# A change to a kernel

A Trainium2 kernel in Tile for eight cores. Each change is traced through the code before it is run; then its result is given, and at the end why.

## The inputs

From the reference program:

~~~python
D_MODEL = 1024
BATCH = 1
SEQ = 128
DEPTH = 1
DEC_BATCH = 1
DEC_SEQ = 512
PAST_LEN = 256
GRID_W = 64
POS_BASE = 10000.0
EPS = 1e-6
HG_HEADS = 4
HG_DK = 128
HG_DV = 128
HG_WIDTH = HG_HEADS * HG_DV
HG_CHUNK = 16
SG_GROUPS = 4
SG_WIDTH = 512
SG_GROUP_DIM = SG_WIDTH // SG_GROUPS
SG_CHUNK = 128
POOL_WINDOWS = (2, 4, 8, 16)
POOL_WIDTH = 512
POOL_GROUP_DIM = POOL_WIDTH // len(POOL_WINDOWS)
N_BRANCH = 3
IN_COLS = 5 * HG_WIDTH + 2 * SG_WIDTH + POOL_WIDTH + N_BRANCH * D_MODEL
D_FF = 2816
CONV_WIDTH = 3
N_MOD = 6
kernel_name = "hybrid_hgrn2_sgmlp_pool_diffusion_step"
_drawn_inputs = setup_float32
def setup_float32(seed: int = 0) -> dict:
    key = jax.random.key(0)
    ks = jax.random.split(key, 32)
    f32 = jnp.float32
    nrm = lambda k, shape, s: jax.random.normal(k, shape, f32) * s
    D = D_MODEL
    return {
        'x_prompt': nrm(ks[0], (BATCH, SEQ, D), 1.0),
        'x_sample': nrm(ks[1], (DEC_BATCH, DEC_SEQ, D), 1.0),
        'c': nrm(ks[2], (DEC_BATCH, D), 1.0),
        'state_hgrn': nrm(ks[3], (DEC_BATCH, DEPTH, 2, HG_HEADS, HG_DK, HG_DV), 0.5),
        'c_ctx': nrm(ks[4], (D,), 1.0),
        'norm_mix': 1.0 + nrm(ks[5], (DEPTH, D), 0.05),
        'norm_ffn': 1.0 + nrm(ks[6], (DEPTH, D), 0.05),
        'w_ada': nrm(ks[7], (DEPTH, D, N_MOD * D), 0.5 * D ** -0.5),
        'b_ada': nrm(ks[8], (DEPTH, N_MOD * D), 0.02),
        'w_in': nrm(ks[9], (DEPTH, D, IN_COLS), D ** -0.5),
        'lb_logits': nrm(ks[10], (DEPTH, 2, HG_WIDTH), 0.5),
        'hg_norm': 1.0 + nrm(ks[11], (DEPTH, HG_DV), 0.05),
        'w_branch_hg': nrm(ks[12], (DEPTH, HG_WIDTH, D), HG_WIDTH ** -0.5),
        'w_branch_sg': nrm(ks[13], (DEPTH, SG_WIDTH, D), SG_WIDTH ** -0.5),
        'w_branch_pool': nrm(ks[14], (DEPTH, POOL_WIDTH, D), POOL_WIDTH ** -0.5),
        'w_out': nrm(ks[15], (DEPTH, D, D), D ** -0.5),
        'sg_norm': 1.0 + nrm(ks[16], (DEPTH, SG_WIDTH), 0.05),
        'sg_w': nrm(ks[17], (DEPTH, SG_GROUPS, SG_CHUNK, SG_CHUNK), SG_CHUNK ** -0.5),
        'sg_b': 1.0 + nrm(ks[18], (DEPTH, SG_GROUPS, SG_CHUNK), 0.1),
        'pool_w': nrm(ks[19], (DEPTH, len(POOL_WINDOWS), POOL_GROUP_DIM, POOL_GROUP_DIM), POOL_GROUP_DIM ** -0.5),
        'pool_scale': 1.0 + nrm(ks[20], (DEPTH, POOL_WIDTH), 0.1),
        'ffn_up': nrm(ks[21], (DEPTH, D, 2 * D_FF), D ** -0.5),
        'ffn_conv_w': nrm(ks[22], (DEPTH, CONV_WIDTH, 2 * D_FF), CONV_WIDTH ** -0.5),
        'ffn_conv_b': nrm(ks[23], (DEPTH, 2 * D_FF), 0.02),
        'ffn_down': nrm(ks[24], (DEPTH, D_FF, D), D_FF ** -0.5),
        'final_norm': 1.0 + nrm(ks[25], (D,), 0.05),
    }
def setup_float32(seed=0):
    import zlib
    import numpy as np
    out = dict(_drawn_inputs(seed))
    spreads = {}
    factors = {'state_hgrn': 25.202,
     'norm_ffn': 4.078,
     'hg_norm': 8.0,
     'sg_norm': 8.0,
     'sg_b': 5.271,
     'pool_scale': 4.014,
     'ffn_conv_b': 8.0}
    for name, (base, spread) in spreads.items():
        noise = np.random.default_rng([zlib.crc32(name.encode()), seed]).standard_normal(out[name].shape)
        drawn = base * np.exp(spread * noise) if base else spread * noise
        out[name] = __import__('jax').numpy.asarray(drawn.astype(out[name].dtype))
    for name, factor in factors.items():
        out[name] = (out[name] * factor).astype(out[name].dtype)
    return out
def setup_inputs():
    return {k: jnp.asarray(v).astype(jnp.bfloat16) for k, v in setup_float32(0).items()}
~~~

## The kernel

This version passes the check below. Parts that the changes do not touch are left out, as marked.

~~~python
import numpy as np
import ml_dtypes
import concourse.bass as bass
from concourse import mybir
F32 = mybir.dt.float32
BF = mybir.dt.bfloat16
U16 = mybir.dt.uint16
AF = mybir.ActivationFunctionType
ALU = mybir.AluOpType
G8 = [list(range(8))]
D = 1024
EPS = 1e-6
NLEV = 7
def input_shard_spec():
    return {}
def _consts():
    bf = ml_dtypes.bfloat16
    t = np.arange(128)
    s_, t_ = np.meshgrid(t, t, indexing="ij")
    T = np.zeros((NLEV + 2, 128, 128), np.float32)
    M = np.zeros((6, 128, 32), np.uint16)
    for lv in range(NLEV):
        B = 128 >> lv
        m = (t_ // B) * B + B // 2 - 1
        right = (t_ % B) >= B // 2
        T[lv] = np.where(right, (s_ > m) & (s_ <= t_), (s_ > t_) & (s_ <= m))
    T[NLEV] = s_ <= t_
    T[NLEV + 1] = s_ > t_
    u, v = np.meshgrid(np.arange(32), np.arange(32), indexing="ij")
    for n, B in enumerate((32, 16, 8, 4, 2)):
        M[n] = np.tile((u // B == v // B) & (u % B < B // 2) & (v % B >= B // 2), (4, 1))
    M[5] = np.tile(u == v, (4, 1))
# ... lines 33 to 43 left out
        def full(n):
            a = np.zeros((n, n), np.float32)
            for q in range(n):
                lo, hi = max(q - w // 2, 0), min(q + w // 2, n)
                a[lo:hi, q] = 1.0 / (hi - lo)
                a[q, q] -= 1.0
            return a
# ... lines 51 to 59 left out
        per.append(np.concatenate(cols, axis=1))
    return np.stack(per).astype(np.uint16), pos
def kernel(tc, ins, outs):
# ... lines 63 to 67 left out
    sp = nc.sync.partition_id()
    vp = nc.vector.partition_id()
    V, A, P, T = nc.vector, nc.scalar, nc.gpsimd, nc.tensor
    NT, NM = (NLEV + 2) * 128, 6 * 32
    SET6 = "natural_log_exp_and_others"
    def dep(a, b, sync=False):
        tc.add_manual_dep(a.ins, b.ins.name, mybir.DependencyInfo(
            mybir.DependencyClass.Sync if sync else mybir.DependencyClass.NoSync, mybir.DependencyReason.DATA),
            reason="order")
    last = {}
    def load(out, in_, after=None, eng=None):
        eng = eng or nc.sync
        i = eng.dma_start(out=out, in_=in_)
        if id(eng) in last:
            dep(i, last[id(eng)])
        last[id(eng)] = i
        if after is not None:
            dep(i, after, True)
        return i
    import contextlib
    st = contextlib.ExitStack()
    with st:
        cp = st.enter_context(tc.sbuf_pool(name="const", bufs=1))
        wp = st.enter_context(tc.sbuf_pool(name="wts", bufs=1))
        wk = st.enter_context(tc.sbuf_pool(name="work", bufs=1))
# ... lines 93 to 96 left out
        xo = p0.tile([80, D], BF, name="xo")
        pos_t = p0.tile([80, D], BF, name="pos_t")
        rowsA = cp.tile([16, 128], BF, name="rowsA")
        idt = cp.tile([128, 128], BF, name="idt")
# ... lines 101 to 107 left out
        pre6 = A.preload_act_table_set(SET6)
        dep(pre6, last[id(nc.scalar)])
        wada_v = ins["w_ada"][0].rearrange("(k p) c -> p k c", p=128)
        wadaA = wp.tile([128, 8, 256], BF, name="wadaA")
        load(wadaA[:], wada_v[:, :, bass.ds(sp * 256, 256)])
        badaA = cp.tile([1, 256], BF, name="badaA")
        load(badaA[:], ins["b_ada"][:, bass.ds(sp * 256, 256)])
        rows = cp.tile([64, 128], BF, name="rows")
        RO = {}
# ... lines 117 to 123 left out
        NR = r0
        win = ins["w_in"][0].rearrange("(k p) c -> p k c", p=128)
        wf = wp.tile([128, 8, 128], BF, name="wf")
        wq = wp.tile([128, 8, 128], BF, name="wq")
        wi = wp.tile([128, 8, 320], BF, name="wi")
        wg = wp.tile([128, 8, 512], BF, name="wg")
# ... lines 130 to 132 left out
        CA = cp.tile([128, NT + NM + 128 + 768], U16, name="CA")
# ... lines 134 to 139 left out
        ones = cp.tile([128, 128], BF, name="ones")
        V.memset(ones[:], 1.0)
        eps = cp.tile([128, 1], F32, name="eps")
        V.memset(eps[:], EPS)
        def gather(src, dst, pat="R p f -> S p R f"):
            with tc.collective(replica_groups=G8, shared_outs=[dst], sems=1) as cc:
                inc = cc.remote_dma_broadcast_einops(dst, src, remote_sem=cc.sems[0], repeat=pat)
                cc.wait_inc(cc.sems[0], inc, acquire=[dst])
        def a2a(src, dst, pat="R p S f -> S p R f"):
            with tc.collective(replica_groups=G8, shared_outs=[dst], sems=1) as cc:
                inc = cc.remote_dma_broadcast_einops(dst, src, remote_sem=cc.sems[0], rearrange=pat)
                cc.wait_inc(cc.sems[0], inc, acquire=[dst])
        def bc(ap, n):
            return ap.unsqueeze(2).to_broadcast([ap.shape[0], ap.shape[1], n])
        vec = cp.tile([128, 64], F32, name="vec")
        hT_own = None
        xT = wk.tile([128, 8, 80], F32, name="xT")
        hT = wk.tile([128, 8, 640], BF, name="hT", tag="hT")
        cw = cp.tile([128, 6, 4], F32, name="cw")
        wsT = cp.tile([128, 128], BF, name="wsT")
        bcol = cp.tile([128, 1], F32, name="bcol")
        modA = wk.tile([128, 2, 8, 2], F32, name="modA")
        modB = wk.tile([128, 4, 8, 2], F32, name="modB")
        sc = wk.tile([128, 8, 2], BF, name="sc")
        A1 = wk.tile([128, 8, 2], F32, name="A1")
        xf = wk.tile([80, D], BF, name="xf")
        xgr = [p0.tile([128, 8, 328 - 8 * h], BF, name=f"xg{h}") for h in range(2)]
        xgs = [t[:, :, 0:320].rearrange("p r (k t) -> p r k t", k=4) for t in xgr]
        xhTs = [wk.tile([128, 328 - 8 * h], BF, name=f"xhT{h}") for h in range(2)]
        with tc.psum_pool(name="ps0", bufs=1) as ps0:
            pr = ps0.tile([128, 16], BF, name="pr")
            T.transpose(pr[:], rowsA[:], idt[:16, :16])
            vc = wk.tile([128, 16], F32, name="vc")
            ivc = V.tensor_copy(vc[:], pr[:])
            ec = wk.tile([128, 16], F32, name="ec")
# ... lines 175 to 183 left out
            sq = p0.tile([80, D], BF, name="sq")
            ss = wk.tile([80, 1], F32, name="ss")
# ... lines 186 to 189 left out
            xh = p0.tile([80, D], BF, name="xh")
            pm = ps0.tile([128, 2, 2], F32, name="pm")
# ... lines 192 to 198 left out
            for h in range(2):
                V.tensor_scalar(xh[:, h * 512:h * 512 + 512], xf[:, h * 512:h * 512 + 512], ss[:], None, op0=ALU.mult)
                px = ps0.tile([128, 4, 80], BF, name=f"px{h}")
# ... lines 202 to 205 left out
            pv = ps0.tile([128, 64], BF, name="pv")
            i_ = T.transpose(pv[:, :NR], rows[:NR, :], idt[:NR, :NR])
            dep(i_, ipx)
            wt0 = ps0.tile([128, 512], F32, name="wt0")
# ... lines 210 to 229 left out
            s0 = cp.tile([128, 128], BF, name="s0")
# ... lines 231 to 236 left out
            wadaB = wp.tile([128, 8, 512], BF, name="wadaB")
            sgw = cp.tile([128, 128], BF, name="sgw")
            load(sgw[:], ins["sg_w"][0][bass.ds(hs, 1), :, :].rearrange("a t s -> t (a s)"))
            rows2 = cp.tile([1, 128], BF, name="rows2")
            load(rows2[:], ins["sg_b"][0][bass.ds(hs, 1), :])
            vgain = cp.tile([128, 64], BF, name="vgain")
            load(vgain[:], ins["sg_norm"][0][bass.ds(sp * 64, 64)].partition_broadcast(128))
            crows = cp.tile([4, 704], BF, name="crows")
# ... lines 245 to 250 left out
        p2 = s2.enter_context(tc.sbuf_pool(name="p2", bufs=1, reuse_waits="tile"))
        o_snd = wk.tile([128, 8, 80], BF, name="o_snd")
        o_rcv = wk.tile([128, 8, 80], BF, name="o_rcv")
        sg_snd = wk.tile([64, 8, 80], BF, name="sg_snd")
        sg_rcv = wk.tile([64, 8, 80], BF, name="sg_rcv")
        pz_snd = wk.tile([128, 8, 2, 80], BF, name="pz_snd")
        pz_rcv = wk.tile([128, 8, 2, 80], BF, name="pz_rcv")
        P.memset(pz_snd[64:128, :, 1, :], 0.0)
        g_snd = wk.tile([128, 3, 8, 80], BF, name="g_snd")
        thg = wk.tile([128, 3, 8, 80], BF, name="thg")
        hgate = wk.tile([128, 4, 80], F32, name="hgate")
        merged = wk.tile([128, 8, 80], BF, name="merged")
        A2 = wk.tile([128, 8, 2], F32, name="A2")
        wsg = wb.tile([64, 8, D], BF, name="wsg")
        wpl = wb.tile([64, 8, 128], BF, name="wpl")
        wbp = wb.tile([128, 4, D], BF, name="wbp")
        wbh = wb.tile([128, 4, D], BF, name="wbh")
        wo = wb.tile([128, 8, D], BF, name="wo")
        wu = wp.tile([128, 8, 2, 352], BF, name="wu")
        wd = wp.tile([128, 3, D], BF, name="wd")
        with tc.psum_pool(name="psX", bufs=1) as psX, tc.psum_pool(name="psB", bufs=2) as psB:
            zf = psX.tile([128, 5, 128], F32, name="zf", tag="x")
            zqs = psB.tile([128, 512], F32, name="zqs", tag="w")
            zqp = psB.tile([128, 128], F32, name="zqp", tag="w")
# ... lines 275 to 286 left out
            eq = p2.tile([128, 640], F32, name="eq")
# ... lines 288 to 290 left out
            e = p2.tile([128, 5, 128], F32, name="e")
# ... lines 292 to 295 left out
            L = p2.tile([128, 5, 128], F32, name="L")
            A.activation(L[:], e[:], AF.Ln, bias=1.0)
            Lb = p2.tile([128, 5, 128], BF, name="Lb")
            iLb = V.tensor_copy(Lb[:], L[:])
            f = p2.tile([128, 5, 128], F32, name="f")
            A.activation(f[:], L[:], AF.Exp, scale=-1.0)
            ktok = p2.tile([128, 5, 128], BF, name="ktok")
            V.tensor_tensor(ktok[:], e[:], f[:], op=ALU.mult)
            A.activation(eq[:], eq[:], AF.Exp, scale=-1.0)
            PM = p2.tile([128, 2, 640], BF, name="PM")
            q1 = vp % 2
            def slot(e_, lo, hi):
                return PM[:, bass.ds(e_, 1), lo:hi].rearrange("p a t -> p (a t)")
            for src, lo, hi in ((zqs, 0, 512), (zqp, 512, 640)):
                V.scalar_tensor_tensor(slot(1 - q1, lo, hi), src[:], float(128 ** -0.5), eq[:, lo:hi], op0=ALU.mult, op1=ALU.mult)
            pk = psB.tile([128, 5, 128], BF, name="pk", tag="w")
# ... lines 312 to 314 left out
            Eall = p2.tile([128, NLEV + 1, 640], BF, name="Eall")
            Ev = []
            for l0, l1 in ((0, 4), (4, 8)):
                Dp = psB.tile([128, 4, 128], F32, name="Dp", tag="d")
# ... lines 319 to 324 left out
            Wc = p2.tile([128, 5, 32], BF, name="Wc")
            V.memset(Wc[:], 0.0)
            def blocks(dst, g0, g1):
                for j in range(5):
                    for b in range(4):
                        c0 = j * 128 + b * 32
                        T.matmul(dst[b * 32:b * 32 + 32, j, :], lhsT=g0[:, c0:c0 + 32], rhs=g1[:, c0:c0 + 32], start=True, stop=True)
            X = psX.tile([128, 5, 128], F32, name="X", tag="x")
            for lv in range(NLEV):
                B = 128 >> lv
                Dp = psB.tile([128, 4, 128], F32, name="Dp", tag="d")
                for j in range(4):
                    T.matmul(Dp[:, j, :], lhsT=Lb[:, j, :], rhs=Tt[:, lv, :], start=True, stop=True)
                E = Eall[:, lv, :]
# ... lines 339 to 349 left out
                else:
                    W = psB.tile([128, 5, 32], F32, name="W", tag="w")
                    blocks(W, Gt, Gt)
                    V.copy_predicated(Wc[:], Mt[:, lv - 2, :].unsqueeze(1).to_broadcast([128, 5, 32]), W[:])
                if lv == 1:
                    Dp = psB.tile([128, 4, 128], F32, name="Dp", tag="d")
                    for j in range(4):
                        T.matmul(Dp[:, j, :], lhsT=Tt[:, NLEV + 1, :], rhs=Lb[:, j, :], start=True, stop=True)
                    kend = p2.tile([128, 5, 128], BF, name="kend")
                    A.activation(Eall[:, NLEV, 0:512], Dp[:].rearrange("p j t -> p (j t)"), AF.Exp, scale=-1.0)
                    V.tensor_tensor(kend[:].rearrange("p j t -> p (j t)"), Eall[:, NLEV, :], ktok[:].rearrange("p j t -> p (j t)"), op=ALU.mult)
                    pdc = psB.tile([128, 5, 2], F32, name="pdc", tag="w")
                    for j in range(5):
                        T.matmul(pdc[:, j, :], lhsT=Lb[:, j, :], rhs=ones[:, 0:2], start=True, stop=True)
                    dec = p2.tile([128, 10], F32, name="dec")
                    A.activation(dec[:], pdc[:].rearrange("p j s -> p (j s)"), AF.Exp, scale=-1.0)
                if lv == 4:
                    Dp = psB.tile([128, 4, 128], F32, name="Dp", tag="d")
                    for j in range(4):
                        T.matmul(Dp[:, j, :], lhsT=Lb[:, j, :], rhs=Tt[:, NLEV, :], start=True, stop=True)
                    qpre = p2.tile([128, 4, 128], BF, name="qpre")
                    A.activation(qpre[:], Dp[:], AF.Exp, scale=-1.0)
                    V.tensor_tensor(qpre[:].rearrange("p j t -> p (j t)"), qpre[:].rearrange("p j t -> p (j t)"), slot(1 - q1, 0, 512), op=ALU.mult)
                if lv == 2:
                    W = psB.tile([128, 5, 32], F32, name="W", tag="w")
                    blocks(W, PM[:, 0, :], PM[:, 1, :])
                    V.copy_predicated(Wc[:], Mt[:, 5, :].unsqueeze(1).to_broadcast([128, 5, 32]), W[:])
                    Ssb = p2.tile([128, 5, 128], BF, name="Ssb")
# ... lines 378 to 380 left out
            itok = p2.tile([128, 5, 128], BF, name="itok")
            ztok = p2.tile([128, 5, 192], BF, name="ztok")
            for j0, j1 in ((0, 4), (4, 5)):
                zi = psB.tile([128, 4, 128], F32, name="zi", tag="f")
# ... lines 385 to 388 left out
            for j0, j1 in ((0, 2), (2, 4), (4, 5)):
                zi = psB.tile([128, 2, 192], F32, name="zu", tag="f")
# ... lines 391 to 394 left out
            U = psB.tile([128, 4, 128], F32, name="U", tag="d")
            for j in range(4):
                T.matmul(U[:, j, :], lhsT=kend[:, j, :], rhs=itok[:, j, :], start=True, stop=True)
            Up = psB.tile([128, 128], F32, name="Up", tag="w")
            iU = T.matmul(Up[:], lhsT=kend[:, 4, :], rhs=itok[:, 4, :], start=True, stop=True)
            Sall = p2.tile([128, 4, 128], F32, name="Sall")
            tp = [q1 * 3, q1 + 1, 2 - q1, q1 * (-3) + 3]
            def dsl(t, e_):
                return t[:, bass.ds(e_, 1), :].rearrange("p a v -> p (a v)")
# ... lines 404 to 408 left out
            Sb = p2.tile([128, 4, 128], BF, name="Sb")
            V.tensor_copy(Sb[:], Sall[:])
            oT = psX.tile([128, 5, 128], F32, name="oT", tag="x")
# ... lines 412 to 416 left out
            sfin = wk.tile([128, 128], BF, name="sfin")
            V.tensor_copy(sfin[:], Up[:])
            uv = p2.tile([128, 5, 128], BF, name="uv")
# ... lines 420 to 423 left out
            vsq = p2.tile([128, 5, 64], F32, name="vsq")
            V.tensor_tensor(vsq[:], uv[:, :, 64:128], uv[:, :, 64:128], op=ALU.mult)
            vss = p2.tile([128, 5], F32, name="vss")
            V.tensor_reduce(vss[:], vsq[:], axis=mybir.AxisListType.X, op=ALU.add)
            vssa = p2.tile([128, 8, 5], F32, name="vssa")
            gather(vss[:], vssa[:])
            a2a(o_snd[:], o_rcv[:])
            pws = psB.tile([128, 128], BF, name="pws", tag="w")
            T.transpose(pws[:], sgw[:], idt[:])
            V.tensor_copy(wsT[:], pws[:])
            pb = psB.tile([128, 2], F32, name="pb", tag="w")
            T.matmul(pb[:], lhsT=rows2[:], rhs=ones[0:1, 0:2], start=True, stop=True)
            V.tensor_copy(bcol[:], pb[:, 0:1])
            ppl = psX.tile([64, 5, 128], F32, name="ppl", tag="x")
# ... lines 438 to 445 left out
            V.tensor_copy(pz_snd[0:64, :, 1, :].rearrange("p r (j i) -> p j r i", j=5), ppl[:].rearrange("p j (r i) -> p j r i", r=8))
            px2 = psB.tile([128, 8, 80], BF, name="px2", tag="w")
# ... lines 448 to 452 left out
            sp_o, mins = {}, []
            def gate_matmul(m):
                pe_, dv_, ac_ = {3: (None, None, None), 2: (None, "vr", "vre"), 0: ("psg", "sg", "vre"), 1: (None, "sg", "vre")}[m]
                zs = psB.tile([128, 512], F32, name="zs", tag="d")
                zp = psB.tile([128, 128], F32, name="zp", tag="f")
                for k in range(8):
                    lw = wg[:, k, m * 128:(m + 1) * 128]
                    T.matmul(zs[:], lhsT=lw, rhs=hT[:, k, 0:512], start=k == 0, stop=k == 7)
                    i_ = T.matmul(zp[:], lhsT=lw, rhs=hT[:, k, 512:640], start=k == 0, stop=k == 7)
                    if pe_ and k == 7:
                        dep(i_, sp_o[pe_])
                tg = p2.tile([128, 640], F32, name="tg", bufs=2)
                i_ = A.activation(tg[:, 0:512], zs[:], AF.Exp, scale=-1.0)
                dep(i_, pre6)
                if ac_:
                    dep(i_, sp_o[ac_])
                i_ = A.activation(tg[:, 512:640], zp[:], AF.Exp, scale=-1.0)
                dep(i_, pre6)
                tgs.append(i_)
                i_ = V.tensor_scalar(tg[:], tg[:], float(2.0 ** 60), None, op0=ALU.min)
                mins.append(i_)
                if dv_:
                    dep(i_, sp_o[dv_])
                A.activation(tg[:], tg[:], AF.Ln, bias=1.0)
                return zs, zp, tg
            def spread(t):
                return (t[:, 0:512].rearrange("p (j r i) -> p j r i", j=4, r=8), t[:, 512:640].rearrange("p (r i) -> p r i", r=8))
            tgs = []
            zs, zp, tg = gate_matmul(3)
            A.activation(tg[:], tg[:], AF.Exp, scale=-1.0)
            tv, tpv = spread(tg)
            V.tensor_tensor(pz_snd[:, :, 0, 0:64].rearrange("p r (j i) -> p j r i", j=4), tv,
                            zs[:].rearrange("p (j r i) -> p j r i", j=4, r=8), op=ALU.mult)
            ipz = V.tensor_tensor(pz_snd[:, :, 0, 64:80], tpv, zp[:].rearrange("p (r i) -> p r i", r=8), op=ALU.mult)
            a2a(pz_snd[:].rearrange("p r m t -> p r (m t)"), pz_rcv[:].rearrange("p r m t -> p r (m t)"))
            def spatial():
                vr = p2.tile([128, 5], F32, name="vr")
                sp_o["vr"] = V.tensor_reduce(vr[:], vssa[:].rearrange("p r j -> p j r"), axis=mybir.AxisListType.X, op=ALU.add)
                i0 = A.activation(vr[:], vr[:], AF.Ln, scale=1.0 / 512, bias=eps[:])
                dep(i0, pre6)
                sp_o["vre"] = A.activation(vr[:], vr[:], AF.Exp, scale=-0.5)
                vn = p2.tile([128, 5, 64], BF, name="vn")
                for j in range(5):
                    V.scalar_tensor_tensor(vn[:, j, :], uv[:, j, 64:128], vr[:, j:j + 1], vgain[:], op0=ALU.mult, op1=ALU.mult)
                pmx = psB.tile([128, 320], F32, name="pmx", tag="w")
                T.matmul(pmx[:], lhsT=wsT[:], rhs=vn[:].rearrange("p j c -> p (j c)"), start=True, stop=True)
                osg = p2.tile([128, 5, 64], BF, name="osg")
                V.scalar_tensor_tensor(osg[:], pmx[:].rearrange("p (j c) -> p j c", j=5), bcol[:], uv[:, :, 0:64], op0=ALU.add, op1=ALU.mult)
                psg = psB.tile([64, 5, 128], BF, name="psg", tag="w")
                for j in range(5):
                    sp_o["psg"] = T.transpose(psg[:, j, :], osg[:, j, :], idt[:])
                sp_o["sg"] = V.tensor_copy(sg_snd[:].rearrange("p r (j i) -> p j r i", j=5), psg[:].rearrange("p j (r i) -> p j r i", r=8))
                a2a(sg_snd[:], sg_rcv[:])
            spatial()
            for m in (2, 0, 1):
                zs, zp, tg = gate_matmul(m)
                tv, tpv = spread(tg)
                A.activation(g_snd[:, m, :, 0:64].rearrange("p r (j i) -> p j r i", j=4), tv, AF.Exp, scale=-1.0)
                A.activation(g_snd[:, m, :, 64:80], tpv, AF.Exp, scale=-1.0)
                a2a(g_snd[:, m], thg[:, m])
            hh = wk.tile([128, 1], F32, name="hh")
            V.tensor_copy(hh[:], vec[:, RO["hgn"]:RO["hgn"] + 1])
            V.tensor_scalar(hgate[:], pz_rcv[:].rearrange("p (h e) m t -> p h e m t", e=2)[:, :, 0, 0, :], hh[:], None, op0=ALU.mult)
            load(wpl[:], ins["pool_w"][0].rearrange("g (a c) d -> c (g a) d", c=64), after=Ev[0])
            wov = ins["w_out"][0].rearrange("(r c) d -> c r d", c=128)
            wbpv = ins["w_branch_pool"][0].rearrange("(r c) d -> c r d", c=128)
            wbhv = ins["w_branch_hg"][0].rearrange("(r c) d -> c r d", c=128)
            wsgv = ins["w_branch_sg"][0].rearrange("(r c) d -> c r d", c=64)
            load(wbp[:], wbpv, after=Ev[0])
            load(wbh[:], wbhv, after=Ev[2])
            load(wsg[:, 0:4, :], wsgv[:, 0:4, :], after=Ev[4])
            load(wsg[:, 4:8, :], wsgv[:, 4:8, :], after=Ev[6])
            badaB = cp.tile([1, 512], BF, name="badaB")
            load(badaB[:], ins["b_ada"][:, bass.ds(sp * 512 + 2048, 512)])
            for q in range(2):
                load(wadaB[:, q * 4:q * 4 + 4, :], wada_v[:, q * 4:q * 4 + 4, bass.ds(sp * 512 + 2048, 512)], after=(ipz, mins[1])[q])
            for q in range(2):
                load(wo[:, q * 2:q * 2 + 2, :], wov[:, q * 2:q * 2 + 2, :], after=(sp_o["sg"], mins[3])[q])
        s2.close()
        s3 = contextlib.ExitStack()
        p3 = s3.enter_context(tc.sbuf_pool(name="p3", bufs=1, reuse_waits="tile"))
        CH = ((0, 48), (48, 80))
        x1c = [wk.tile([128, 8, hi - lo], F32, name=f"x1{n}") for n, (lo, hi) in enumerate(((0, 49), (48, 80)))]
        h2c = [wk.tile([128, 8, hi - lo], BF, name=f"h2o{n}") for n, (lo, hi) in enumerate(((0, 49), (48, 80)))]
        h2g = [wk.tile([128, 8, 8, hi - lo], BF, name=f"h2g{n}") for n, (lo, hi) in enumerate(((0, 49), (48, 80)))]
        with tc.psum_pool(name="psC", bufs=2) as psC:
            pp1 = psC.tile([128, 4, 80], F32, name="pp1", tag="s")
            for g in range(4):
                for a in range(2):
                    T.matmul(pp1[:, g, :], lhsT=wpl[:, 2 * g + a, :], rhs=pz_rcv[0:64, 2 * g + a, 1, :], start=a == 0, stop=a == 1)
            pool_o = p3.tile([128, 4, 80], BF, name="pool_o")
            i_ = V.tensor_tensor(pool_o[:], pp1[:], bc(vec[:, RO["psc"]:RO["psc"] + 4], 80), op=ALU.mult)
            macc = p3.tile([128, 2, 320], BF, name="macc")
            def branch(gi, kt, lhs, rhs):
                pb_ = psC.tile([128, 2, 512], F32, name="pb_", tag="big", bufs=3)
                for b in range(2):
                    for m in range(4):
                        for k in range(kt):
                            M_ = b * 4 + m
                            T.matmul(pb_[:, b, m * 80:(m + 1) * 80], lhsT=lhs(k, M_), rhs=rhs(k), start=k == 0, stop=k == kt - 1)
                th = thg[:, gi].rearrange("p (b m) t -> p b (m t)", b=2)
                return pb_[:, :, 0:320], th
            pbp, th = branch(2, 4, lambda k, m: wbp[:, k, m * 128:(m + 1) * 128], lambda k: pool_o[:, k, :])
            paces = [V.tensor_tensor(macc[:], th, pbp, op=ALU.mult)]
            osum = p3.tile([128, 4, 80], F32, name="osum")
            ov = o_rcv[:].rearrange("p (h e) t -> p h e t", e=2)
            V.tensor_tensor(osum[:], ov[:, :, 0, :], ov[:, :, 1, :], op=ALU.add)
            osq = p3.tile([128, 320], BF, name="osq")
            A.activation(osq[:], osum[:].rearrange("p h t -> p (h t)"), AF.Square)
            pss = psC.tile([128, 320], F32, name="pss", tag="s")
            T.matmul(pss[:], lhsT=ones[:], rhs=osq[:], start=True, stop=True)
            ors = p3.tile([128, 320], F32, name="ors")
            A.activation(ors[:], pss[:], AF.Ln, scale=1.0 / 128, bias=eps[:])
            A.activation(ors[:], ors[:], AF.Exp, scale=-0.5)
            V.tensor_tensor(osum[:], osum[:], hgate[:], op=ALU.mult)
            on = p3.tile([128, 4, 80], BF, name="on")
            i_ = V.tensor_tensor(on[:].rearrange("p h t -> p (h t)"), osum[:].rearrange("p h t -> p (h t)"), ors[:], op=ALU.mult)
            for q in (2, 3):
                load(wo[:, q * 2:q * 2 + 2, :], wov[:, q * 2:q * 2 + 2, :], after=i_)
            pbh, th = branch(0, 4, lambda k, m: wbh[:, k, m * 128:(m + 1) * 128], lambda k: on[:, k, :])
            mt = p3.tile([128, 2, 320], BF, name="mt")
            paces.append(V.tensor_tensor(mt[:], th, pbh, op=ALU.mult))
            V.tensor_tensor(macc[:], macc[:], mt[:], op=ALU.add)
            pbs, th = branch(1, 8, lambda k, m: wsg[:, k, m * 128:(m + 1) * 128], lambda k: sg_rcv[:, k, :])
            V.tensor_tensor(mt[:], th, pbs, op=ALU.mult)
            V.tensor_tensor(merged[:].rearrange("p (b m) t -> p b (m t)", b=2), macc[:], mt[:], op=ALU.add)
            wuv = ins["ffn_up"][0].rearrange("(k p) (a c) -> p k a c", p=128, a=2)
            for q in range(2):
                for a in range(2):
                    load(wu[:, q * 4:q * 4 + 4, a, :], wuv[:, q * 4:q * 4 + 4, a, bass.ds(sp * 352, 352)], after=paces[q])
            pmB = psC.tile([128, 4, 2], F32, name="pmB", tag="s")
            for m in range(4):
                for k in range(8):
                    T.matmul(pmB[:, m, :], lhsT=wadaB[:, k, m * 128:m * 128 + 128], rhs=sc[:, k, :], start=k == 0, stop=False)
                T.matmul(pmB[:, m, :], lhsT=badaB[:, m * 128:m * 128 + 128], rhs=ones[0:1, 0:2], start=False, stop=True)
            modB_own = wk.tile([128, 8], F32, name="modB_own")
# ... lines 589 to 591 left out
            pc = psC.tile([128, 6, 4], BF, name="pc", tag="s")
            for a in range(2):
                for m in range(3):
                    w = 128 if m < 2 else 96
                    T.transpose(pc[:w, a * 3 + m, :], crows[:, a * 352 + m * 128:a * 352 + m * 128 + w], idt[:4, :4])
# ... lines 597 to 599 left out
            po = [psC.tile([128, 4, 80], F32, name=f"po{b}", tag="s") for b in range(2)]
# ... lines 601 to 604 left out
            for n, (lo, hi) in enumerate(((0, 49), (48, 80))):
                x1, h2o, w = x1c[n], h2c[n], hi - lo
                parts = [(lo, min(hi, 64), 1)] + ([(64, hi, 0)] if hi > 64 else [])
                sq_ = p3.tile([128, 8, w], BF, name=f"sqa{n}")
                xn = p3.tile([128, 8, w], F32, name=f"xn{n}")
# ... lines 610 to 618 left out
                p_ = psC.tile([128, w], F32, name=f"pa{n}", tag="s")
                for k in range(8):
                    laststat = T.matmul(p_[:], lhsT=ones[:], rhs=sq_[:, k, :], start=k == 0, stop=k == 7)
                r_ = p3.tile([128, w], F32, name=f"ra{n}")
                A.activation(r_[:], p_[:], AF.Ln, scale=1.0 / D, bias=eps[:])
# ... lines 624 to 628 left out
        sall = wk.tile([128, 8, 128], BF, name="sall")
# ... lines 630 to 633 left out
        UW = (385, 258)
        h2n = [lt.tile([128, 8, UW[n]], BF, name=f"h2n{n}") for n in range(2)]
# ... lines 636 to 649 left out
        acts = [[lt.tile([128, (384, 257)[n]], BF, name=f"act{n}{m}") for m in range(3)] for n in range(2)]
        y_snd = [lt.tile([128, 8, 8, hi - lo], BF, name=f"ysnd{n}") for n, (lo, hi) in enumerate(CH)]
        y_rcv = [lt.tile([128, 8, 8, hi - lo], BF, name=f"yrcv{n}") for n, (lo, hi) in enumerate(CH)]
        fos = [lt.tile([hi - lo, D], BF, name=f"fo{n}") for n, (lo, hi) in enumerate(CH)]
        falls = [lt.tile([hi - lo, 8, D], BF, name=f"fall{n}") for n, (lo, hi) in enumerate(CH)]
        with tc.psum_pool(name="psD", bufs=2) as psD, tc.psum_pool(name="psE", bufs=1) as psE:
            def up(n):
                for m in range(3):
                    w = 128 if m < 2 else 96
                    cvs = []
                    for a in range(2):
                        U = psD.tile([128, UW[n]], F32, name="U", tag=f"u{a}")
# ... lines 662 to 672 left out
                        L_ = (384, 257)[n]
                        ci = a * 3 + m
                        cv = lt.tile([128, L_], F32, name=f"cv{a}{n}", bufs=2)
                        cb = lt.tile([128, L_], BF if a else F32, name=f"cb{a}{n}", bufs=2)
# ... lines 677 to 685 left out
                    sl = lt.tile([128, (384, 257)[n]], BF, name=f"sl{n}", bufs=2)
# ... lines 687 to 689 left out
            def down(n, m0, m1):
                for M_ in range(m0, m1):
                    y = psD.tile([128, 384], F32, name="y", tag="y" if n == 0 else ("y", "u0", "u1")[M_ % 3], **({"bufs": 3} if n == 0 or M_ % 3 == 0 else {}))
# ... lines 693 to 711 left out
            def total(n):
                lo, hi = CH[n]
                w = hi - lo
                y2 = psE.tile([128, 8, w], F32, name=f"y2{n}", tag="y2")
                for r in range(8):
                    pe_last[n] = T.matmul(y2[:].rearrange("p m t -> p (m t)"), lhsT=idt[:], rhs=y_rcv[n][:, r].rearrange("p m t -> p (m t)"),
                             start=r == 0, stop=r == 7)
                return y2
            def final(n, y2):
                lo, hi = CH[n]
                w = hi - lo
                x2 = lt.tile([128, 8, w], F32, name=f"x2{n}")
                V.tensor_tensor(x2[:], y2[:], x1c[n][:, :, 0:w], op=ALU.add)
                xb2 = lt.tile([128, 8, w], BF, name=f"xb2{n}")
                V.tensor_tensor(xb2[:], x2[:], bc(vec[:, RO["fin"]:RO["fin"] + 8], w), op=ALU.mult)
                sq_ = lt.tile([128, 8, w], BF, name=f"sqf{n}")
                A.activation(sq_[:], x2[:], AF.Square)
                p_ = psD.tile([w, 1], F32, name=f"pq{n}", tag="y", bufs=3)
                for k in range(8):
                    ipq = T.matmul(p_[:], lhsT=sq_[:, k, :], rhs=ones[:, 0:1], start=k == 0, stop=k == 7)
                pf = psE.tile([w, D], BF, name=f"pf{n}", tag="y2")
# ... lines 733 to 735 left out
                r3 = lt.tile([w, 1], F32, name=f"r3{n}")
# ... lines 737 to 749 left out
            wtile = psE.tile([128, 512], F32, name="wtile", tag="y2")
# ... lines 751 to 770 left out
~~~

## The check

Each version is built for the chip and then run in the instruction-level simulator with its race detector on. The run must end, and the outputs must be finite and agree with the reference within bounds. A version can fail by a data race, a semaphore race, a deadlock, NaN or inf, wrong values, a read of memory that it has not written, or a refusal by the build. The simulator fills memory that was never written with NaN and refuses most reads of bytes that still belong to an earlier tile. Tile gives a tile its slot at its first write; tiles of one tag take their slots in the order in which the code first writes them, while other ready work may be reordered; a deadlock over slots is found when the kernel is built.

## Change 1, to the kernel above

~~~diff
--- before.py
+++ after.py
@@ -253,9 +253,9 @@
         o_rcv = wk.tile([128, 8, 80], BF, name="o_rcv")
         sg_snd = wk.tile([64, 8, 80], BF, name="sg_snd")
         sg_rcv = wk.tile([64, 8, 80], BF, name="sg_rcv")
-        pz_snd = wk.tile([128, 8, 2, 80], BF, name="pz_snd")
-        pz_rcv = wk.tile([128, 8, 2, 80], BF, name="pz_rcv")
-        P.memset(pz_snd[64:128, :, 1, :], 0.0)
+        pz_snd = wk.tile([128, 8, 128], BF, name="pz_snd")
+        pz_rcv = wk.tile([128, 8, 128], BF, name="pz_rcv")
+        P.memset(pz_snd[64:128, :, 48:128], 0.0)
         g_snd = wk.tile([128, 3, 8, 80], BF, name="g_snd")
         thg = wk.tile([128, 3, 8, 80], BF, name="thg")
         hgate = wk.tile([128, 4, 80], F32, name="hgate")
@@ -443,48 +443,36 @@
                     terms.append((j + 1, 4))
                 for n_, (sj, bi) in enumerate(terms):
                     T.matmul(ppl[:, j, :], lhsT=ztok[:, sj, 128:192], rhs=bandt[:, bi, :], start=n_ == 0, stop=n_ == len(terms) - 1)
-            V.tensor_copy(pz_snd[0:64, :, 1, :].rearrange("p r (j i) -> p j r i", j=5), ppl[:].rearrange("p j (r i) -> p j r i", r=8))
+            V.tensor_copy(pz_snd[0:64, :, 48:128].rearrange("p r (j i) -> p j r i", j=5), ppl[:].rearrange("p j (r i) -> p j r i", r=8))
             px2 = psB.tile([128, 8, 80], BF, name="px2", tag="w")
             for k in range(8):
                 i_ = T.transpose(px2[:, k, :], xf[:, k * 128:(k + 1) * 128], idt[:80, :80])
                 dep(i_, iU)
             i_ = A.activation(xT[:], px2[:], AF.Copy)
             dep(i_, pre6)
-            sp_o, mins = {}, []
-            def gate_matmul(m):
-                pe_, dv_, ac_ = {3: (None, None, None), 2: (None, "vr", "vre"), 0: ("psg", "sg", "vre"), 1: (None, "sg", "vre")}[m]
-                zs = psB.tile([128, 512], F32, name="zs", tag="d")
-                zp = psB.tile([128, 128], F32, name="zp", tag="f")
-                for k in range(8):
-                    lw = wg[:, k, m * 128:(m + 1) * 128]
-                    T.matmul(zs[:], lhsT=lw, rhs=hT[:, k, 0:512], start=k == 0, stop=k == 7)
-                    i_ = T.matmul(zp[:], lhsT=lw, rhs=hT[:, k, 512:640], start=k == 0, stop=k == 7)
-                    if pe_ and k == 7:
-                        dep(i_, sp_o[pe_])
-                tg = p2.tile([128, 640], F32, name="tg", bufs=2)
-                i_ = A.activation(tg[:, 0:512], zs[:], AF.Exp, scale=-1.0)
-                dep(i_, pre6)
-                if ac_:
-                    dep(i_, sp_o[ac_])
-                i_ = A.activation(tg[:, 512:640], zp[:], AF.Exp, scale=-1.0)
-                dep(i_, pre6)
-                tgs.append(i_)
-                i_ = V.tensor_scalar(tg[:], tg[:], float(2.0 ** 60), None, op0=ALU.min)
-                mins.append(i_)
-                if dv_:
-                    dep(i_, sp_o[dv_])
-                A.activation(tg[:], tg[:], AF.Ln, bias=1.0)
-                return zs, zp, tg
-            def spread(t):
-                return (t[:, 0:512].rearrange("p (j r i) -> p j r i", j=4, r=8), t[:, 512:640].rearrange("p (r i) -> p r i", r=8))
-            tgs = []
-            zs, zp, tg = gate_matmul(3)
+            sp_o = {}
+            tp_ = T.partition_id()
+            off = (tp_ % 2) * 256
+            zs = psB.tile([128, 256], F32, name="zgs", tag="d")
+            zp = psB.tile([128, 128], F32, name="zgp", tag="f")
+            for k in range(8):
+                lw = wg[:, k, 384:512]
+                T.matmul(zs[:], lhsT=lw, rhs=hT[:, k, bass.ds(off, 256)], start=k == 0, stop=k == 7)
+                T.matmul(zp[:], lhsT=lw, rhs=hT[:, k, 512:640], start=k == 0, stop=k == 7)
+            tg = p2.tile([128, 384], F32, name="tg")
+            i_ = A.activation(tg[:, 0:256], zs[:], AF.Exp, scale=-1.0)
+            dep(i_, pre6)
+            izg = A.activation(tg[:, 256:384], zp[:], AF.Exp, scale=-1.0)
+            dep(izg, pre6)
+            V.tensor_scalar(tg[:], tg[:], float(2.0 ** 60), None, op0=ALU.min)
+            A.activation(tg[:], tg[:], AF.Ln, bias=1.0)
             A.activation(tg[:], tg[:], AF.Exp, scale=-1.0)
-            tv, tpv = spread(tg)
-            V.tensor_tensor(pz_snd[:, :, 0, 0:64].rearrange("p r (j i) -> p j r i", j=4), tv,
-                            zs[:].rearrange("p (j r i) -> p j r i", j=4, r=8), op=ALU.mult)
-            ipz = V.tensor_tensor(pz_snd[:, :, 0, 64:80], tpv, zp[:].rearrange("p (r i) -> p r i", r=8), op=ALU.mult)
-            a2a(pz_snd[:].rearrange("p r m t -> p r (m t)"), pz_rcv[:].rearrange("p r m t -> p r (m t)"))
+            V.tensor_tensor(pz_snd[:, :, 0:32].rearrange("p r (j i) -> p j r i", j=2),
+                            tg[:, 0:256].rearrange("p (j r i) -> p j r i", j=2, r=8),
+                            zs[:].rearrange("p (j r i) -> p j r i", j=2, r=8), op=ALU.mult)
+            ipz = V.tensor_tensor(pz_snd[:, :, 32:48], tg[:, 256:384].rearrange("p (r i) -> p r i", r=8),
+                                  zp[:].rearrange("p (r i) -> p r i", r=8), op=ALU.mult)
+            a2a(pz_snd[:], pz_rcv[:])
             def spatial():
                 vr = p2.tile([128, 5], F32, name="vr")
                 sp_o["vr"] = V.tensor_reduce(vr[:], vssa[:].rearrange("p r j -> p j r"), axis=mybir.AxisListType.X, op=ALU.add)
@@ -504,15 +492,54 @@
                 sp_o["sg"] = V.tensor_copy(sg_snd[:].rearrange("p r (j i) -> p j r i", j=5), psg[:].rearrange("p j (r i) -> p j r i", r=8))
                 a2a(sg_snd[:], sg_rcv[:])
             spatial()
+            osum = wk.tile([128, 4, 80], F32, name="osum")
+            ov = o_rcv[:].rearrange("p (h e) t -> p h e t", e=2)
+            V.tensor_tensor(osum[:], ov[:, :, 0, :], ov[:, :, 1, :], op=ALU.add)
+            osq = p2.tile([128, 4, 80], BF, name="osq")
+            V.tensor_tensor(osq[:], osum[:], osum[:], op=ALU.mult)
+            pss = psB.tile([128, 320], F32, name="pss", tag="w")
+            ipss = T.matmul(pss[:], lhsT=ones[:], rhs=osq[:].rearrange("p h t -> p (h t)"), start=True, stop=True)
+            ors = p2.tile([128, 320], F32, name="ors")
+            i_ = A.activation(ors[:], pss[:], AF.Ln, scale=1.0 / 128, bias=eps[:])
+            dep(i_, pre6)
+            iors = A.activation(ors[:], ors[:], AF.Exp, scale=-0.5)
+            zr = pz_rcv[:].rearrange("p (h e) t -> p h e t", e=2)
+            hg_ = vec[:, RO["hgn"]:RO["hgn"] + 1]
+            for a, b, c_ in ((0, 32, zr[:, :, 0, 0:32]), (32, 64, zr[:, :, 1, 0:32]), (64, 80, zr[:, :, 0, 32:48])):
+                V.tensor_scalar(hgate[:, :, a:b], c_, hg_, None, op0=ALU.mult)
+            pp1 = psB.tile([128, 4, 80], F32, name="pp1", tag="w")
+            for g in range(4):
+                for a in range(2):
+                    ipp = T.matmul(pp1[:, g, :], lhsT=wpl[:, 2 * g + a, :], rhs=pz_rcv[0:64, 2 * g + a, 48:128], start=a == 0, stop=a == 1)
+            pool_o = wk.tile([128, 4, 80], BF, name="pool_o")
+            V.tensor_tensor(pool_o[:], pp1[:], bc(vec[:, RO["psc"]:RO["psc"] + 4], 80), op=ALU.mult)
+            V.tensor_tensor(osum[:], osum[:], hgate[:], op=ALU.mult)
+            on = wk.tile([128, 4, 80], BF, name="on")
+            ion = V.tensor_tensor(on[:].rearrange("p h t -> p (h t)"), osum[:].rearrange("p h t -> p (h t)"), ors[:], op=ALU.mult)
+            pre21 = A.preload_act_table_set("sigmoid_and_friends")
+            dep(pre21, sp_o["vre"])
+            dep(pre21, iors)
+            gsig = []
             for m in (2, 0, 1):
-                zs, zp, tg = gate_matmul(m)
-                tv, tpv = spread(tg)
-                A.activation(g_snd[:, m, :, 0:64].rearrange("p r (j i) -> p j r i", j=4), tv, AF.Exp, scale=-1.0)
-                A.activation(g_snd[:, m, :, 64:80], tpv, AF.Exp, scale=-1.0)
+                zs = psB.tile([128, 512], F32, name="zs", tag="d")
+                zp = psB.tile([128, 128], F32, name="zp", tag="f")
+                for k in range(8):
+                    lw = wg[:, k, m * 128:(m + 1) * 128]
+                    i_ = T.matmul(zs[:], lhsT=lw, rhs=hT[:, k, 0:512], start=k == 0, stop=k == 7)
+                    T.matmul(zp[:], lhsT=lw, rhs=hT[:, k, 512:640], start=k == 0, stop=k == 7)
+                    if m == 1 and k == 0:
+                        dep(i_, sp_o["psg"])
+                        dep(i_, ipss)
+                        dep(i_, ipp)
+                i_ = A.activation(g_snd[:, m, :, 0:64].rearrange("p r (j i) -> p j r i", j=4),
+                                  zs[:].rearrange("p (j r i) -> p j r i", j=4, r=8), AF.Sigmoid)
+                dep(i_, pre21)
+                i_ = A.activation(g_snd[:, m, :, 64:80], zp[:].rearrange("p (r i) -> p r i", r=8), AF.Sigmoid)
+                dep(i_, pre21)
+                gsig.append(i_)
                 a2a(g_snd[:, m], thg[:, m])
-            hh = wk.tile([128, 1], F32, name="hh")
-            V.tensor_copy(hh[:], vec[:, RO["hgn"]:RO["hgn"] + 1])
-            V.tensor_scalar(hgate[:], pz_rcv[:].rearrange("p (h e) m t -> p h e m t", e=2)[:, :, 0, 0, :], hh[:], None, op0=ALU.mult)
+            pre6 = A.preload_act_table_set(SET6)
+            dep(pre6, gsig[-1])
             load(wpl[:], ins["pool_w"][0].rearrange("g (a c) d -> c (g a) d", c=64), after=Ev[0])
             wov = ins["w_out"][0].rearrange("(r c) d -> c r d", c=128)
             wbpv = ins["w_branch_pool"][0].rearrange("(r c) d -> c r d", c=128)
@@ -525,9 +552,8 @@
             badaB = cp.tile([1, 512], BF, name="badaB")
             load(badaB[:], ins["b_ada"][:, bass.ds(sp * 512 + 2048, 512)])
             for q in range(2):
-                load(wadaB[:, q * 4:q * 4 + 4, :], wada_v[:, q * 4:q * 4 + 4, bass.ds(sp * 512 + 2048, 512)], after=(ipz, mins[1])[q])
-            for q in range(2):
-                load(wo[:, q * 2:q * 2 + 2, :], wov[:, q * 2:q * 2 + 2, :], after=(sp_o["sg"], mins[3])[q])
+                load(wadaB[:, q * 4:q * 4 + 4, :], wada_v[:, q * 4:q * 4 + 4, bass.ds(sp * 512 + 2048, 512)], after=(ipz, ion)[q])
+            load(wo[:, :, 0:256], wov[:, :, 0:256], after=gsig[1])
         s2.close()
         s3 = contextlib.ExitStack()
         p3 = s3.enter_context(tc.sbuf_pool(name="p3", bufs=1, reuse_waits="tile"))
@@ -536,54 +562,38 @@
         h2c = [wk.tile([128, 8, hi - lo], BF, name=f"h2o{n}") for n, (lo, hi) in enumerate(((0, 49), (48, 80)))]
         h2g = [wk.tile([128, 8, 8, hi - lo], BF, name=f"h2g{n}") for n, (lo, hi) in enumerate(((0, 49), (48, 80)))]
         with tc.psum_pool(name="psC", bufs=2) as psC:
-            pp1 = psC.tile([128, 4, 80], F32, name="pp1", tag="s")
-            for g in range(4):
-                for a in range(2):
-                    T.matmul(pp1[:, g, :], lhsT=wpl[:, 2 * g + a, :], rhs=pz_rcv[0:64, 2 * g + a, 1, :], start=a == 0, stop=a == 1)
-            pool_o = p3.tile([128, 4, 80], BF, name="pool_o")
-            i_ = V.tensor_tensor(pool_o[:], pp1[:], bc(vec[:, RO["psc"]:RO["psc"] + 4], 80), op=ALU.mult)
             macc = p3.tile([128, 2, 320], BF, name="macc")
+            pe_b = [None]
             def branch(gi, kt, lhs, rhs):
                 pb_ = psC.tile([128, 2, 512], F32, name="pb_", tag="big", bufs=3)
                 for b in range(2):
                     for m in range(4):
                         for k in range(kt):
                             M_ = b * 4 + m
-                            T.matmul(pb_[:, b, m * 80:(m + 1) * 80], lhsT=lhs(k, M_), rhs=rhs(k), start=k == 0, stop=k == kt - 1)
+                            pe_b[0] = T.matmul(pb_[:, b, m * 80:(m + 1) * 80], lhsT=lhs(k, M_), rhs=rhs(k), start=k == 0, stop=k == kt - 1)
                 th = thg[:, gi].rearrange("p (b m) t -> p b (m t)", b=2)
                 return pb_[:, :, 0:320], th
             pbp, th = branch(2, 4, lambda k, m: wbp[:, k, m * 128:(m + 1) * 128], lambda k: pool_o[:, k, :])
             paces = [V.tensor_tensor(macc[:], th, pbp, op=ALU.mult)]
-            osum = p3.tile([128, 4, 80], F32, name="osum")
-            ov = o_rcv[:].rearrange("p (h e) t -> p h e t", e=2)
-            V.tensor_tensor(osum[:], ov[:, :, 0, :], ov[:, :, 1, :], op=ALU.add)
-            osq = p3.tile([128, 320], BF, name="osq")
-            A.activation(osq[:], osum[:].rearrange("p h t -> p (h t)"), AF.Square)
-            pss = psC.tile([128, 320], F32, name="pss", tag="s")
-            T.matmul(pss[:], lhsT=ones[:], rhs=osq[:], start=True, stop=True)
-            ors = p3.tile([128, 320], F32, name="ors")
-            A.activation(ors[:], pss[:], AF.Ln, scale=1.0 / 128, bias=eps[:])
-            A.activation(ors[:], ors[:], AF.Exp, scale=-0.5)
-            V.tensor_tensor(osum[:], osum[:], hgate[:], op=ALU.mult)
-            on = p3.tile([128, 4, 80], BF, name="on")
-            i_ = V.tensor_tensor(on[:].rearrange("p h t -> p (h t)"), osum[:].rearrange("p h t -> p (h t)"), ors[:], op=ALU.mult)
-            for q in (2, 3):
-                load(wo[:, q * 2:q * 2 + 2, :], wov[:, q * 2:q * 2 + 2, :], after=i_)
+            load(wo[:, :, 256:512], wov[:, :, 256:512], after=paces[0])
             pbh, th = branch(0, 4, lambda k, m: wbh[:, k, m * 128:(m + 1) * 128], lambda k: on[:, k, :])
             mt = p3.tile([128, 2, 320], BF, name="mt")
             paces.append(V.tensor_tensor(mt[:], th, pbh, op=ALU.mult))
+            for q in (2, 3):
+                load(wo[:, :, q * 256:q * 256 + 256], wov[:, :, q * 256:q * 256 + 256], after=paces[1])
             V.tensor_tensor(macc[:], macc[:], mt[:], op=ALU.add)
             pbs, th = branch(1, 8, lambda k, m: wsg[:, k, m * 128:(m + 1) * 128], lambda k: sg_rcv[:, k, :])
             V.tensor_tensor(mt[:], th, pbs, op=ALU.mult)
-            V.tensor_tensor(merged[:].rearrange("p (b m) t -> p b (m t)", b=2), macc[:], mt[:], op=ALU.add)
+            paces.append(V.tensor_tensor(merged[:].rearrange("p (b m) t -> p b (m t)", b=2), macc[:], mt[:], op=ALU.add))
             wuv = ins["ffn_up"][0].rearrange("(k p) (a c) -> p k a c", p=128, a=2)
             for q in range(2):
                 for a in range(2):
-                    load(wu[:, q * 4:q * 4 + 4, a, :], wuv[:, q * 4:q * 4 + 4, a, bass.ds(sp * 352, 352)], after=paces[q])
+                    load(wu[:, q * 4:q * 4 + 4, a, :], wuv[:, q * 4:q * 4 + 4, a, bass.ds(sp * 352, 352)], after=paces[2])
             pmB = psC.tile([128, 4, 2], F32, name="pmB", tag="s")
             for m in range(4):
                 for k in range(8):
-                    T.matmul(pmB[:, m, :], lhsT=wadaB[:, k, m * 128:m * 128 + 128], rhs=sc[:, k, :], start=k == 0, stop=False)
+                    i_ = T.matmul(pmB[:, m, :], lhsT=wadaB[:, k, m * 128:m * 128 + 128], rhs=sc[:, k, :], start=k == 0, stop=False)
+                    dep(i_, pe_b[0])
                 T.matmul(pmB[:, m, :], lhsT=badaB[:, m * 128:m * 128 + 128], rhs=ones[0:1, 0:2], start=False, stop=True)
             modB_own = wk.tile([128, 8], F32, name="modB_own")
             V.tensor_copy(modB_own[:], pmB[:].rearrange("p m s -> p (m s)"))
@@ -593,7 +603,8 @@
             for a in range(2):
                 for m in range(3):
                     w = 128 if m < 2 else 96
-                    T.transpose(pc[:w, a * 3 + m, :], crows[:, a * 352 + m * 128:a * 352 + m * 128 + w], idt[:4, :4])
+                    i_ = T.transpose(pc[:w, a * 3 + m, :], crows[:, a * 352 + m * 128:a * 352 + m * 128 + w], idt[:4, :4])
+                    dep(i_, pe_b[0])
             for a in range(2):
                 V.tensor_copy(cw[:, a * 3:a * 3 + 2, :], pc[:, a * 3:a * 3 + 2, :])
                 V.tensor_copy(cw[:96, a * 3 + 2, :], pc[:96, a * 3 + 2, :])
@@ -620,7 +631,8 @@
                 for k in range(8):
                     laststat = T.matmul(p_[:], lhsT=ones[:], rhs=sq_[:, k, :], start=k == 0, stop=k == 7)
                 r_ = p3.tile([128, w], F32, name=f"ra{n}")
-                A.activation(r_[:], p_[:], AF.Ln, scale=1.0 / D, bias=eps[:])
+                i_ = A.activation(r_[:], p_[:], AF.Ln, scale=1.0 / D, bias=eps[:])
+                dep(i_, pre6)
                 lastexp = A.activation(r_[:], r_[:], AF.Exp, scale=-0.5)
                 V.tensor_tensor(xn[:], xn[:], r_[:].unsqueeze(1).to_broadcast([128, 8, w]), op=ALU.mult)
                 for l_, h_, s in parts:
~~~

### Trace

1. The hunks in order.
 - Hunk 1: `pz_snd` and `pz_rcv` go from [128, 8, 2, 80] to [128, 8, 128]; the memset covers partitions 64–127, columns 48–127.
 - Hunk 2: the `ppl` copy targets columns 48:128. `gate_matmul(3)` is replaced by inline code over 256 sample columns chosen by `off`, plus 128 prompt columns; PSUM tags d and f. `mins`, `tgs` and `spread` go.
 - Hunk 3: `osum`, `osq`, `pss`, `ors`, `hgate`, `pp1`, `pool_o` and `on` move into the psX/psB scope, `pss` and `pp1` on tag w; Sigmoid replaces the Exp/Ln/Exp gates under a new table preload; `hh` goes.
 - Hunk 4: `wadaB` and `wo` loads change their pacing.
 - Hunk 5: psC loses `pp1` and `pss`; `wo` is loaded by column quarters; new `pe_b` edges.
 - Hunks 6 and 7: order edges on the `pc` transposes and on the Ln.

2. Does the new `pz_snd` get all its bytes? Partitions 0–63 receive columns 0–31 (two chunks of 16), 32–47 (prompt) and 48–127 (the `ppl` copy, 5 × 16 = 80). Partitions 64–127 receive 0–47 from the same two multiplies and 48–127 from the memset. That is 128 columns on 128 partitions for each r of 0..7. `a2a(pz_snd[:], pz_rcv[:])` passes a 3-D operand matching "R p S f". Covered in full.

3. Is the split by core parity read back correctly? An even core has `off` 0 and computes hT columns 0–255, an odd one 256–511. For j = 0, 1 the destination r holds sixteen tokens per j, so an even source supplies local tokens 0–31 and an odd one 32–63. The reader takes `zr[:, :, 0, 0:32]` into 0:32, `zr[:, :, 1, 0:32]` into 32:64, and `zr[:, :, 0, 32:48]` into 64:80. The view "(h e)" pairs sources 2h and 2h+1, as the earlier reader's e = 0 pick did. With r = 7, j = 1, i = 15 the odd source's column is 31 and lands at 63. The indices agree. The loading line for `wg` is left out; the even core of a pair already had to hold that head for that earlier pick to hold, and that the odd core holds the same head is likely only.

4. Do the new PSUM tiles fit? `zgs` takes 256 × 4 = 1024 bytes, `zgp` 512, `pss` 1280 and `pp1` 4 × 80 × 4 = 1280; each is inside one 2 KiB bank. psX needs two banks (2560 bytes) and psB three tags times two, so eight in all, unchanged. The g = 3 slice of `pp1` ends at 1280 bytes, so no matmul crosses a bank. Accumulation groups are closed one after another, which the Trainium skill's PSUM page allows.

5. Does the tag w order stall? The code order is pws, pb, px2, pmx, psg, pss, pp1. `pmx` is freed by the `osg` multiply and `psg` by the `sg_snd` copy, so `pss` and `pp1` can each get a slot. The edges on m = 1 name `sp_o["psg"]`, `ipss` and `ipp`, all created earlier in code. No cycle shows in those lines.

6. Are the early operands of the moved normalisation written? `o_rcv` is acquired by the a2a traced before `pws`; `pz_rcv` by its a2a; `vec` at `RO["hgn"]` was already read by the old `hh` line at the same stage. `osq` is written whole by the square before `pss` reads it. `hgate` gets 32 + 32 + 16 = 80 columns before `osum` is multiplied. These close.

7. `pp1` also reads weights: `lhsT=wpl[:, 2 * g + a, :]`. Who writes `wpl` before that? Its tile comes from `wsg, wpl, wbp, wbh, wo` in `wb`, with no data. The printed fill is `load(wpl[:], ins["pool_w"][0].rearrange("g (a c) d -> c (g a) d", c=64), after=Ev[0])`. That line is unchanged context and stands after the gate loop and after `pre6 = A.preload_act_table_set(SET6)`.
 - In the older code the load was traced inside psB's scope and `pp1` in psC's, so the matmul came after the load and received a true read-after-write dependency.
 - Now the first trip (g = 0, a = 0) reads `wpl[:, 0, :]` with no traced write behind it; so do the middle trip (g = 2, a = 0, index 4) and the last (g = 3, a = 1, index 7). Dependencies follow the access history in trace order, so the only relation to the later load is write-after-read: the load has to wait for the matmuls.
 - Could another line have filled `wpl`? The omitted lines between its creation and `pp1` belong to the projection and level code, and the full-tile load that remains is the tile's fill. `after=Ev[0]` pins the load only behind an early event and does not move it ahead of readers.
 - Could reordering save it? No: a ready load may be moved early only if it respects the readers recorded before it. The tile also has no slot at that point, since a slot is given at first write.
 So all eight matmuls read 64 × 128 weights that nothing has written.

8. Does the Sigmoid path hold? `AF.Sigmoid` from PSUM into bf16 SBUF is legal for ScalarE, and both writes cover 64 + 16 columns. The preload names "sigmoid_and_friends", while the Trainium skill's page on activation LUTs lists `sigmoid_and_others` as the set with sigmoid. Whether the first spelling is known to the builder cannot be read from the printed code, so it stays a lesser doubt.

9. Do the `wo` quarters cover the tile? 0:256, 256:512, then q = 2 and 3 give 512:768 and 768:1024, all eight k. The `wadaB` paces are `ipz` and `ion`, both defined above. `pe_b[0]` is set by the three branches before pmB uses it. These are complete.

10. Removed waits: dropping `mins` and `tgs` leaves no printed reader of either name. The new `T.partition_id()` feeds `off` at 0 or 256, and 256 columns end at 512 at most, inside hT.

11. Weighing: the layout, parity split and PSUM use hold. The set name is a possible refusal resting on an unseen list. The `wpl` read ahead of its only printed load is certain on every schedule, and the load cannot pass it. The forecast is a read of never-written memory at the first `pp1` matmul; NaN in `pool_o` would only follow from it.

Verdict before the run: it reads memory that it has not written, or goes out of bounds (chance of passing: 4 in 100).

### Result

The version read memory that it had not written, or went out of bounds.

~~~text
concourse.bass_interp.WorkerFailure: Worker process crashed during simulation: 1 (exit code 1), 2 (exit code 1), 3 (exit code 1), 4 (exit code 1), 5 (exit code 1), 6 (exit code 1), 8 (exit code 1)
Worker 1 raised RuntimeError: Attempt to read data for sbuf tensor wpl_296 (id: 58) accessed memory that's uninitialized
(The other workers' errors are in this exception's `raised`, and on stderr.)
~~~

## Trying a fix

Step 7 found this fault: worker 1's message names the SBUF tensor `wpl_296` (id 58) as uninitialized, which is the `lhsT` of the moved `pp1` matmuls. A repair must trace the one fill of `wpl` before them, keeping `Ev[0]` and its place in the order of loads.

~~~diff
--- before.py
+++ after.py
@@ -508,4 +508,5 @@
             for a, b, c_ in ((0, 32, zr[:, :, 0, 0:32]), (32, 64, zr[:, :, 1, 0:32]), (64, 80, zr[:, :, 0, 32:48])):
                 V.tensor_scalar(hgate[:, :, a:b], c_, hg_, None, op0=ALU.mult)
+            load(wpl[:], ins["pool_w"][0].rearrange("g (a c) d -> c (g a) d", c=64), after=Ev[0])
             pp1 = psB.tile([128, 4, 80], F32, name="pp1", tag="w")
             for g in range(4):
@@ -541,5 +542,4 @@
             pre6 = A.preload_act_table_set(SET6)
             dep(pre6, gsig[-1])
-            load(wpl[:], ins["pool_w"][0].rearrange("g (a c) d -> c (g a) d", c=64), after=Ev[0])
             wov = ins["w_out"][0].rearrange("(r c) d -> c r d", c=128)
             wbpv = ins["w_branch_pool"][0].rearrange("(r c) d -> c r d", c=128)
~~~

The load writes all of `wpl[:]` before the eight matmuls in trace order, so each waits for it. No printed load stands between the two places, so `wbp` still follows `wpl`, and no tile or byte is added. `Ev[0]` comes from much earlier work, so no cycle should arise. What remains is a second fault that the early stop hid, in the new receive layout, the table preload or the order edges; the build already accepted the set name. Chance of passing: 86 in 100.

The patched version passed the check.

The run confirms that `wpl` was the fault and that no second one stood behind it in the simulator; the patched version was not run on a chip. The patch cures the fault and gives up no part of the change. Moving the `pp1` loop below the old load would take back part of the move and would not do alone: `dep(i_, ipp)` in the gate loop would then name a matmul that is not yet made. That `Ev[0]` comes from much earlier work is likely only: its fill is left out.

## Why change 1 failed

Tile builds its dependencies from the access history in trace order. A read traced before the tile's write finds no earlier writer, and the later load gets only a write-after-read edge. Before the change, the `pp1` loop stood in psC's scope, below the load, and that order protected it.

A chip would be harmed too (not run): the matmuls would take whatever bytes lay in that SBUF range as weights, and the load would land after them. The rule comes from the language's dependency tracking and the code.

The trace in hindsight. The right cause was reached, and step 7 decided it.

Step 7 leaned on left-out lines in holding that none fills `wpl`; the message settles that. Step 8's doubt over "sigmoid_and_friends" is settled for the build: the failing version reached simulation, and the patched version keeps the name and passes. Step 3 left the `wg` load unseen and argued from the earlier reader's pairing; the pass supports that layout.

Step 1 lists `hgate` among the tiles that move into the psX/psB scope, but it was already computed there, below the gate loop. Step 6 is wrong for the same reason to call the old `hh` read one at the same stage: the new read of `vec` stands above the gate loop, so the old line did not show that `vec` is filled by then. The pass of the patched version does.

To carry over. When a change moves a computation earlier in a Tile kernel, check for every operand, weights included, that the load or instruction that fills it is written above the new place; an `after=` edge on a load written below cannot supply it.
